# A change to a kernel

A Trainium2 kernel in raw Bass. Each change is traced through the code before it is run; then its result is given, and at the end why.

## The inputs

From the reference program:

~~~python
D_MODEL = 1024
BATCH = 1
SEQ = 256
DEPTH = 2
DEC_BATCH = 8
DEC_SEQ = 4
PAST_LEN = 256
PAGE_SIZE = 128
N_HEADS = 8
HEAD_DIM = D_MODEL // N_HEADS
IDX_HEADS = 8
IDX_DIM = 64
IDX_TOPK = 256
IDX_QBLOCK = 64
ATTN_SCALE = HEAD_DIM ** -0.5
ATTN_SPLITS = (N_HEADS * HEAD_DIM,
               2 * N_HEADS * HEAD_DIM,
               3 * N_HEADS * HEAD_DIM,
               3 * N_HEADS * HEAD_DIM + IDX_HEADS * IDX_DIM,
               3 * N_HEADS * HEAD_DIM + IDX_HEADS * IDX_DIM + IDX_DIM)
ATTN_IN = 3 * N_HEADS * HEAD_DIM + IDX_HEADS * IDX_DIM + IDX_DIM + IDX_HEADS
GM_CHUNK = 128
GM_WIDTH = D_MODEL
GM_GROUPS = 8
GM_GROUP_DIM = GM_WIDTH // GM_GROUPS
D_FF = 2816
N_EXPERTS = 8
TOP_K_EXPERTS = 2
D_FF_EXPERT = 3584
N_ATTN_LAYERS = (DEPTH + 1) // 2
N_GMLP_LAYERS = DEPTH // 2
EPS = 1e-6
NEG = -1e30
kernel_name = 'dsa_gmlp_hybrid_step'
~~~

The reference program's inputs, by name, type and shape:

~~~text
x_prompt: float32 [1, 256, 1024]
x_sample: float32 [8, 4, 1024]
cache_k: float32 [1, 20, 128, 8, 128]
cache_v: float32 [1, 20, 128, 8, 128]
cache_kidx: float32 [1, 20, 128, 64]
page_table: int32 [8, 2]
norm_mix: float32 [2, 1024]
norm_ffn: float32 [2, 1024]
attn_w_in: float32 [1, 1024, 3656]
attn_g_q: float32 [1, 128]
attn_g_k: float32 [1, 128]
attn_g_kidx: float32 [1, 64]
attn_w_out: float32 [1, 1024, 1024]
gm_w_in: float32 [1, 1024, 2048]
gm_ln_g: float32 [1, 1024]
gm_ln_b: float32 [1, 1024]
gm_w_s: float32 [1, 8, 128, 128]
gm_b_s: float32 [1, 8, 128]
gm_w_out: float32 [1, 1024, 1024]
ffn_w_gate: float32 [1, 1024, 2816]
ffn_w_up: float32 [1, 1024, 2816]
ffn_w_down: float32 [1, 2816, 1024]
moe_w_router: float32 [1, 1024, 8]
moe_w_gate: float32 [1, 8, 1024, 3584]
moe_w_up: float32 [1, 8, 1024, 3584]
moe_w_down: float32 [1, 8, 3584, 1024]
~~~

## The kernel

This version passes the check below. Parts that the changes do not touch are left out, as marked.

~~~python
import itertools
from contextlib import ExitStack
import concourse.bass as bass
from concourse import mybir
from concourse.alu_op_type import AluOpType as ALU
F32 = mybir.dt.float32
F32R = mybir.dt.float32r
I32 = mybir.dt.int32
ACT = mybir.ActivationFunctionType
AX = mybir.AxisListType
P = 128
D = 1024
# ... lines 13 to 15 left out
NS = NSEQ * TS
T = NP + NS
ROWS = [P, P, NS]
H, HD = 8, 128
# ... lines 20 to 26 left out
E = 8
CH = 512
NCH = DFE // CH
# ... lines 30 to 33 left out
MARK = -3e38
MARKED = -2e38
SCALE = HD ** -0.5
MAXBLK = (T + P - 1) // P
ITEMS = E * MAXBLK
FAR = 1000.0
V_AT = 11
QU = 4
WRING = 4
NV = 5
WD = 3
GATE, UP, DOWN = range(3)
# ... lines 46 to 56 left out
class Bank:
    def __init__(self, banks, full, freed):
        self.banks, self.full_sem, self.freed_sem = banks, full, freed
# ... lines 60 to 63 left out
    def ap(self, name):
        return self.banks[self.index[name] % len(self.banks)]
# ... lines 66 to 78 left out
def build(nc, a, out):
    ctx = ExitStack()
    def sem(name):
        return ctx.enter_context(nc.semaphore(name))
    def sb(name, shape, dt=F32, stack=None):
        return (stack or ctx).enter_context(nc.sbuf_tensor(name, shape, dt))
    def both(name, shape, stack=None):
        with ExitStack() as under:
            bits12 = sb(name + "_r", shape, F32R, stack=under)
        return sb(name, shape, stack=stack), bits12
# ... lines 89 to 105 left out
    iota = sb("iota", [P, P])
# ... lines 107 to 201 left out
    moe = ExitStack()
    wqh = sb("wqh", [P, NH, HALF], F32R, stack=moe)
    assert NH * HALF >= 2 * KD * T + 1024
    htok = sb("htok", [P, 5, D], F32R, stack=moe)
    sel = sb("sel", [P, 3, E], stack=moe)
    slot_of = sb("slot_of", [P, 3, ITEMS + 1], stack=moe)
    comb = sb("comb", [P, 3, ITEMS + 1], stack=moe)
    cnt_i = sb("cnt_i", [1, 1], I32, stack=moe)
    pick = sb("pick", [P, 3, P], F32R, stack=moe)
    pickT = sb("pickT", [P, 3 * P], F32R, stack=moe)
    xgh = sb("xgh", [P, KD, P], F32R, stack=moe)
    xgl = sb("xgl", [P, KD, P], F32R, stack=moe)
    ysb, ysbh = both("ysbh", [P, D], moe)
    xgr, ysbl = both("ysbl", [P, D], moe)
    heTh = sb("heTh", [P, CH], F32R, stack=moe)
    route = ExitStack()
    lg = sb("lg", [P, 3, 2 * E], stack=route)
    wk = sb("wk", [P, 3, 2 * E], stack=route)
    r8 = sb("r8", [P, 3, 8], stack=route)
    l8 = sb("l8", [P, 3, 8], stack=route)
    ex = sb("ex", [P, 3, E], stack=route)
    cden = sb("cden", [P, 3, 4], stack=route)
    pos = sb("pos", [P, 3, E], stack=route)
    cnt = sb("cnt", [P, 8], stack=route)
    route.close()
    heTl = sb("heTl", [P, CH], F32R, stack=moe)
    he = sb("he", [P, CH], stack=moe)
    xtok = sb("xtok", [P, 3, D], stack=moe)
    router_only = ExitStack()
    uT = sb("uT", [P, KD, T], stack=router_only)
    squares = sb("squares", [P, 3, CH], stack=router_only)
    wr = sb("wr", [P, KD, E], stack=router_only)
    wrg = sb("wrg", [P, KD, NS], stack=router_only)
# ... lines 235 to 250 stand in the diff
    a_full, a_act, a_dve = sem("a_full"), sem("a_act"), sem("a_dve")
    b_full, b_act, b_dve = sem("b_full"), sem("b_act"), sem("b_dve")
    A = Bank(banks[0:6], a_full, {"act": a_act, "dve": a_dve})
    B = Bank(banks[6:8], b_full, {"act": b_act, "dve": b_dve})
    w_in = [sem(f"w_in{i}") for i in range(RING)]
    x_in = [sem(f"x_in{i}") for i in range(3)]
    par_in, pt_in, kip_in, gm_in, wr_in, ws_in = (sem(n) for n in
        ("par_in", "pt_in", "kip_in", "gm_in", "wr_in", "ws_in"))
    const, zeros, chain, achain, pchain = (sem(n) for n in ("const", "zeros", "chain", "achain", "pchain"))
    sq_act, sq_dve, root, h_ready = (sem(n) for n in ("sq_act", "sq_dve", "root", "h_ready"))
    par_ok, kisq_ok, kiroot, kiT_ok, kip2_ok, kieps_ok = (sem(n) for n in ("par_ok", "kisq_ok", "kiroot", "kiT_ok", "kip2_ok", "kieps_ok"))
    hg_ready = sem("hg_ready")
    score_ok, masked, smask_ok, selw_ok = (sem(n) for n in ("score_ok", "masked", "smask_ok", "selw_ok"))
    qsq, qroot, qk_ok = (sem(n) for n in ("qsq", "qroot", "qk_ok"))
    neg_ok, exp_ok, p_ok = (sem(n) for n in ("neg_ok", "exp_ok", "p_ok"))
    kt_free, part_used = sem("kt_free"), sem("part_used")
    v_head, v_tail, v_used, o_used = (sem(n) for n in ("v_head", "v_tail", "v_used", "o_used"))
    pair_ok, stat_zero, stat_head = (sem(n) for n in ("pair_ok", "stat_zero", "stat_head"))
    qz_ok = sem("qz_ok")
    stored, kv_stored = sem("stored"), sem("kv_stored")
    ln_ok, lnroot, ws_ok, wsS_ok = (sem(n) for n in ("ln_ok", "lnroot", "ws_ok", "wsS_ok"))
    mk_ok, mix_ok, ln_bad = (sem(n) for n in ("mk_ok", "mix_ok", "ln_bad"))
    moe_zero, neg_m1, ex_ok, sel_ok, items_ok = (sem(n) for n in ("moe_zero", "neg_m1", "ex_ok", "sel_ok", "items_ok"))
    d_head, d_tail, p_tail, d_used = (sem(n) for n in ("d_head", "d_tail", "p_tail", "d_used"))
    h_head, h_tail, hh_head, hh_tail = (sem(n) for n in ("h_head", "h_tail", "hh_head", "hh_tail"))
    q_head, q_tail, q_used = sem("q_head"), sem("q_tail"), sem("q_used")
    usq_ok, usum_ok, r_ok, rk_ok, silu_ok, prod_ok, gelu_ok = (sem(n) for n in
        ("usq_ok", "usum_ok", "r_ok", "rk_ok", "silu_ok", "prod_ok", "gelu_ok"))
    late_ok = sem("late_ok")
    y_half = sem("y_half")
    hs_ok = sem("hs_ok")
    ss_zero, ss_ok, ssum_ok, rroot, uT_ok, wrg_ok = (sem(n) for n in
# ... lines 283 to 292 stand in the diff
    SCORES = {3 + g: g for g in range(6)}
    NU = 6
    unit_tile = [0, 0, 1, 1, 1, 1]
    unit_heads = [range(0, 4), range(4, 8), range(0, 2), range(2, 4), range(4, 6), range(6, 8)]
# ... lines 297 to 324 left out
    for half in range(2):
# ... lines 326 to 328 left out
        for half in range(2):
# ... lines 330 to 365 left out
    for half in range(2):
# ... lines 367 to 386 left out
        for half in range(2):
# ... lines 388 to 409 left out
        last = min(4 * i + 3, NFB - 1)
        stream += [(("fg", i), A.full(("fg", last))), (("fu", i), A.full(("fu", last)))]
    for half in range(2):
        for part in range(3):
# ... lines 414 to 428 left out
    for half in range(2):
# ... lines 430 to 433 left out
    for half in range(2):
        for part in range(3):
            quarters += [(("fd", half, part), "rows", q) for q in range(min(8, NFB - 8 * part) // 2)]
    for half in range(2):
# ... lines 438 to 460 left out
    def of_pair(g, pg, e, part, bank=None):
# ... lines 462 to 478 left out
        return htok[NS * low:NS * low + NS, 4, :]
    def half_of(g, h, ring=ring):
        return ring[expert_slot(g)][:, HALF * h:HALF * h + HALF]
    def place(kind, c, h=1):
# ... lines 483 to 490 stand in the diff
    BASE = {q_used: U0, q_tail: U0, y_out: 2}
    def start_counters(engine, *sems):
        for s in sems:
            engine.sem_inc(s, BASE[s])
# ... lines 495 to 513 left out
    def _(sp):
# ... lines 515 to 518 left out
        for n, (name, _) in enumerate(stream):
# ... lines 520 to 523 left out
            if n == 3:
                sp.wait_ge(pt_in, 16)
                for j in range(NSEQ * PAGES):
                    pg = sp.value_load(pt_i[0:1, j:j + 1], min_val=0, max_val=n_pool - 1)
                    sp.dma_start(kip[:, j, 0, :], a["cache_kidx"][0][bass.ds(pg, 1), :, :].rearrange("o s d -> (o s) d"))\
# ... lines 529 to 600 left out
    def _(pool):
        done = [0]
        def link(ins):
            done[0] += 1
            ins.then_inc(pchain, 1)
            pool.wait_ge(pchain, done[0])
# ... lines 607 to 610 left out
        def select(t, op, fill, base, pattern, cm):
            return nc.gpsimd.affine_select(out=t, in_=t, compare_op=op, fill=fill, base=base, pattern=pattern,
                                           channel_multiplier=cm)
# ... lines 614 to 630 left out
        select(vmask3[:], ALU.is_ge, 0.0, TS - 1, [[0, TS], [TS, NSEQ]], -1).then_inc(const, 1)
        pool.wait_ge(kip_in, 16 * NSEQ * PAGES)
        nc.gpsimd.tensor_copy(kip[:, :, 1, :], kip[:, :, 0, :]).then_inc(kip2_ok, 1)
        def tail_of(n):
            pool.wait_ge(d_head, n + 1)
            nc.gpsimd.tensor_tensor(in_tile(n, ring_r), in_tile(n), its_heads(n).bitcast(F32), ALU.subtract)\
# ... lines 637 to 640 left out
        select(sc0[:], ALU.is_ge, NEG, 0, [[-1, P]], 1)
        select(sc1[:], ALU.is_ge, NEG, P, [[-1, NP]], 1).then_inc(masked, 1)
# ... lines 643 to 651 left out
        select(sc0[:], ALU.is_ge, NEG, 0, [[-1, P]], 1)
        select(sc1[:], ALU.is_ge, NEG, P, [[-1, NP]], 1).then_inc(masked, 1)
# ... lines 654 to 656 left out
        for part in range(2):
# ... lines 658 to 660 left out
        pool.sem_inc(pair_ok, 1)
# ... lines 662 to 664 left out
        pool.wait_ge(*A.freed(("wst", 1)))
        select(wsT[:], ALU.is_ge, 0.0, 0, [[0, 8], [1, P]], -1).then_inc(ws_ok, 1)
        memsets((upper[:], 1.0))
        select(upper[:], ALU.is_ge, 0.0, -1, [[1, P]], -1)
        nc.gpsimd.iota(iota[:], [[1, P]], base=0, channel_multiplier=0, allow_small_or_imprecise_dtypes=True)
# ... lines 670 to 683 stand in the diff
            for blk in range(1, MAXBLK):
                last = nc.gpsimd.tensor_scalar(slot_of[0:r, m, E * blk:E * blk + E], pos[0:r, m, :], -FAR - P * blk, None, ALU.add)
        link(last)
        nc.gpsimd.tensor_copy(slot_of[NS:2 * NS, 2, E:ITEMS], slot_of[0:NS, 2, E:ITEMS]).then_inc(late_ok, 1)
        pool.wait_ge(hoh_ok, 6)
        for m in range(3):
            pool.dma_start(x_rows[P * m + P:P * m + P + ROWS[m], :], token_rows(m, 0).bitcast(F32)).then_inc(x_set, 16)
        pool.dma_start(x_rows[0:P, :], token_rows(0, 0).bitcast(F32)).then_inc(xg_in, 16)
        pool.wait_ge(*A.freed(("ho", 2, 1)))
        pool.wait_ge(x_set, 16 * 3)
        for m in range(3):
            pool.dma_start(x_rows[P * m + P:P * m + P + ROWS[m], :], token_rows(m, 1).bitcast(F32), accum_op=ALU.add)\
                .then_inc(x_set, 16)
        pool.wait_ge(*A.freed(("xo", 2, 1)))
# ... lines 698 to 720 stand in the diff
        for m in range(3):
            pool.dma_start(xtok[0:ROWS[m], m, :], z_rows[P * m + P:P * m + P + ROWS[m], :]).then_inc(xtok_in, 16)
    @block.scalar
    def _(act):
        nonlocal N_STORED
        done = [0]
        def link(ins):
            done[0] += 1
            ins.then_inc(achain, 1)
            act.wait_ge(achain, done[0])
        def copy(dst, src):
            return nc.scalar.activation(dst, src, ACT.Copy)
        def store(dst, src):
            nonlocal N_STORED
            N_STORED += 1
            act.dma_start(dst, src).then_inc(stored, 16)
        split = [0]
        def heads_before(stop):
            while split[0] < stop:
                n = split[0]
                act.wait_ge(*arrived_at[quarters[n][0]])
                ahead, first = (WRING, 0) if n < F0 else (WD, F0)
                if n >= first + ahead:
                    act.wait_ge(d_used, n - ahead + 1)
# ... lines 745 to 750 left out
        start_counters(act, y_out)
        act.dma_start(xin[:, 0, :], x_prompt[0:P, :]).then_inc(x_in[0], 16)
        for r, w in enumerate((a["norm_mix"][0], a["norm_ffn"][0], a["norm_mix"][1], a["norm_ffn"][1])):
# ... lines 754 to 758 left out
        def raw_heads(n, name, chunks, dst):
# ... lines 760 to 795 left out
        nc.scalar.activation(rt[:], B.ap("kissq")[:, 0:T], ACT.Sqrt, scale=1.0 / P).then_inc(b_act, 1)
        def take_indexer(n):
# ... lines 798 to 806 left out
            elif n in SCORES:
# ... lines 808 to 810 left out
                nc.scalar.activation(rl[:, g, :], A.ap(("is", g))[:], ACT.Relu, scale=ID ** -0.5).then_inc(a_act, 1)
# ... lines 812 to 814 left out
        for n in range(17):
# ... lines 816 to 821 left out
            if n >= 1:
# ... lines 823 to 826 left out
                nc.scalar.activation(rt2[:, j % 2, :], B.ap(("qkn", j))[:, 0:T], ACT.Sqrt, bias=epst[:, 0:1],
                                     scale=1.0 / HD).then_inc(b_act, 1)
# ... lines 829 to 944 left out
        nc.scalar.activation(rk[0:NS, 2:3], sums[0:NS, T + 2 * E:T + 2 * E + 1], ACT.Sqrt, bias=epst[0:NS, 0:1],
                             scale=1.0 / D)
        nc.scalar.activation(rt[:], sums[:, 0:T], ACT.Sqrt, bias=epst[:, 0:1], scale=1.0 / D).then_inc(b_act, 1)
        for half in range(2):
            heads_before(GV0 + QU * half + QU + WD)
            for m in range(3):
# ... lines 951 to 953 left out
                nc.scalar.activation(gv[0:r, m, CH * half:CH * half + CH], A.ap(("gv", m, half))[0:r, :], ACT.Gelu,
                                     scale=rk[0:r, m:m + 1]).then_inc(a_act, 1)
# ... lines 956 to 978 left out
        for m in range(KD):
            heads_before(min(GO0 + m + 1 + WD, GO0 + KD))
            act.wait_ge(*A.freed(("go", m)))
            nc.scalar.activation(uT[:, m, :], xT[:, m, :], ACT.Copy, scale=gT[:, 24 + m:25 + m]).then_inc(uT_ok, 1)
# ... lines 983 to 991 left out
        nc.scalar.activation(rtok[:, 0:3], ss[:, 0, 0:3], ACT.Sqrt, bias=epst[:, 0:1], scale=1.0 / D).then_inc(rroot, 1)
# ... lines 993 to 996 left out
        for m in range(3):
            for half in range(2):
                act.wait_ge(*A.full(("ho", m, half)))
                r = ROWS[m]
                nc.scalar.activation(token_rows(m, 0)[:, CH * half:CH * half + CH], A.ap(("ho", m, half))[0:r, :], ACT.Copy,
                                     scale=rtok[0:r, m:m + 1]).then_inc(hoh_ok, 1)
        GA_BANK = [banks[7], banks[1]]
        def take_rows(n, bank, half):
            act.wait_ge(ro_full, n)
# ... lines 1006 to 1014 left out
        def silu(i, c):
            nc.scalar.activation(he[:], banks[c % NCH % 2][:], ACT.Silu).then_inc(sg_ok, 1)
        def take_heT(i, c, dst):
            act.wait_ge(t_full, i * NCH + (c + 1))
            copy(dst, banks[6][:]).then_inc(heTh_ok, 1)
# ... lines 1020 to 1022 left out
        act.wait_ge(moe_zero, 1)
        for half in range(2):
            take_rows(half + 1, banks[6 + half], half)
        for half in range(2):
            act.wait_ge(ga_full, half + 1)
            take_gathered(banks[6 + half], half)
# ... lines 1029 to 1038 left out
        last_item = act.value_load(cnt_i[0:1, 0:1], min_val=E - 1, max_val=ITEMS - 1)
        def act_body(i, tiles):
            halves = 2 * len(tiles)
            last = tiles is LAST
            for p in range(3, halves if last else halves + 3):
                head(i, HPRO + p)
                kind, c = BODY[p // 2 % PER_ITEM]
                if p < halves and tiles[p // 2][0] == DOWN and (p % 2 == 0 or tiles[p // 2] == LAST[-1] and last):
# ... lines 1047 to 1049 left out
                    if c < NCH - 1 or not last:
                        act.wait_ge(*after_half(i, place(GATE, c + 1)))
                        silu(i, c + 1)
                if p == TURN_PICK + 2 and last:
                    act.wait_ge(pg_full, 1)
                    copy(pickT[:, 0:T], banks[7][:, 0:T]).then_inc(pickT_ok, 1)
                if p in TAKE and not last:
                    half = TAKE[p]
                    act.wait_ge(*after_half(i, place(UP, NCH - 1, half)))
                    act.wait_ge(ga_full, i * 2 + (half + 3))
# ... lines 1060 to 1066 stand in the diff
                if last and half == 0:
                    act.wait_ge(y_half, 1)
                elif last:
                    act.wait_ge(*after_half(i, halves - 1))
# ... lines 1071 to 1077 stand in the diff
        act_body(last_item, LAST)
        for k in range(6):
            m, part = k % 3, slice(CH * (k // 3), CH * (k // 3) + CH)
            act.wait_ge(sc_ok, k + 1)
            store(rows_of(o_y, m)[:, part], xtok[0:ROWS[m], m, part])
        act.wait_ge(stored, 16 * N_STORED)
    @block.vector
    def _(dve):
        v = nc.vector
        done = [0]
        def link(ins):
            done[0] += 1
            ins.then_inc(chain, 1)
            dve.wait_ge(chain, done[0])
        split, turned = [F0], [KD]
        def tails_before(stop):
            while split[0] < stop:
                n = split[0]
                dve.wait_ge(d_head, n + 1)
                v.tensor_tensor(in_tile(n, ring_r), in_tile(n), its_heads(n).bitcast(F32), ALU.subtract)\
                 .then_inc(d_tail, 1)
                split[0] += 1
        def h_tail_of(c):
            turned[0] += 1
            dve.wait_ge(h_head, turned[0])
            v.tensor_tensor(hL_r[:, c, :], hL[:, c, :], hT_r[:, c, :].bitcast(F32), ALU.subtract).then_inc(h_tail, 1)
        def raw_tail(n, m, heads):
            turned[0] += 1
            dve.wait_ge(h_head, turned[0])
            v.scalar_tensor_tensor(out=hL_r[:, m, :], in0=xT[:, m, :], scalar=gT[:, 8 * n + m:8 * n + m + 1],
                                   in1=heads[:, m, :].bitcast(F32), op0=ALU.mult, op1=ALU.subtract).then_inc(h_tail, 1)
# ... lines 1109 to 1118 left out
        for c in range(KD):
# ... lines 1120 to 1122 left out
            v.tensor_scalar(hE[:, c, :], A.ap(("xt", c))[:, 0:T], gT[:, c:c + 1], None, ALU.mult).then_inc(hg_ready, 1)
# ... lines 1124 to 1148 left out
        for c in range(KD):
            v.tensor_tensor(hN[:, c, :], hE[:, c, :], rt[:], ALU.mult).then_inc(h_ready, 1)
# ... lines 1151 to 1155 left out
        v.tensor_scalar(wiT[:], A.ap("wi")[0:IH, 64:64 + NS], IH ** -0.5, None, ALU.mult).then_inc(a_dve, 1)
        dve.wait_ge(*A.full("ki"))
        for c in range(KD):
            dve.wait_ge(h_head, c + 1)
            v.tensor_tensor(hE_r[:, c, :], hN[:, c, :], hT_r[:, c, :].bitcast(F32), ALU.subtract).then_inc(h_tail, 1)
        dve.wait_ge(*B.freed("kissq"))
        link(v.reciprocal(rt[:], rt[:]))
        v.scalar_tensor_tensor(out=kiT[:], in0=A.ap("ki")[:, 0:T], scalar=gT[:, 34:35], in1=rt[:],
                               op0=ALU.mult, op1=ALU.mult).then_inc(a_dve, 1)
# ... lines 1165 to 1167 left out
        v.tensor_tensor(selw[:, 1, :], selm[:, 1, :], A.ap("wrep")[:, 0:NS], ALU.mult).then_inc(a_dve, 1)
# ... lines 1169 to 1195 left out
        def rounds():
# ... lines 1197 to 1209 left out
            v.tensor_scalar(sc0[:], sc0[:], MARKED, NEG, ALU.is_gt, ALU.mult).then_inc(smask_ok, 1)
            v.tensor_scalar(sc1[:], sc1[:], MARKED, NEG, ALU.is_gt, ALU.mult).then_inc(smask_ok, 1)
# ... lines 1212 to 1221 left out
        for n in range(16):
            dve.wait_ge(*B.freed(("qkn", n)))
            link(v.reciprocal(rt2[:, n % 2, :], rt2[:, n % 2, :]))
            dst, g = (qT, 32) if n < 8 else (kT, 33)
            v.scalar_tensor_tensor(out=dst[:, n % 8, :], in0=A.ap(("qk", n))[:, 0:T], scalar=gT[:, g:g + 1],
                                   in1=rt2[:, n % 2, :], op0=ALU.mult, op1=ALU.mult).then_inc(a_dve, 1)
# ... lines 1228 to 1236 left out
        for name, dst in (("v", tok), ("kt", ktok)):
            for m in range(3):
                r = ROWS[m]
                dve.wait_ge(*A.full((name, m, 1)))
                v.tensor_copy(dst[0:r, m, CH:D], A.ap((name, m, 1))[0:r, :]).then_inc(a_dve, 1)
# ... lines 1242 to 1253 left out
        def softmax_out(u, rows, nh, w, half):
            dve.wait_ge(exp_ok, u + 1)
            link(v.reciprocal(st[0:rows, 2 * (u % 2) + 1, 4:4 + nh], st[0:rows, 2 * (u % 2) + 1, 0:nh]))
            v.tensor_tensor(half, half, st[0:rows, 2 * (u % 2) + 1, 4:4 + nh].unsqueeze(2).broadcast_to([rows, nh, w]),
                            ALU.mult).then_inc(p_ok, 1)
# ... lines 1259 to 1330 left out
        for f in range(NFB):
# ... lines 1332 to 1334 left out
            v.tensor_tensor(sg[:, f % 2, :], A.ap(("fg", f))[:, 0:T], rt[:], ALU.mult).then_inc(a_dve, 1)
# ... lines 1336 to 1339 left out
            v.tensor_tensor(hhl[:, f, :], A.ap(("fu", f))[:, 0:T], rt[:], ALU.mult).then_inc(a_dve, 1)
            dve.wait_ge(*A.freed(("fu", f)))
            dve.wait_ge(silu_ok, f + 1)
            v.tensor_tensor(hhl[:, f, :], hhl[:, f, :], sg[:, f % 2, :], ALU.mult).then_inc(prod_ok, 1)
# ... lines 1344 to 1346 left out
        for half in range(2):
# ... lines 1348 to 1362 left out
        v.tensor_tensor(wrg[:, :, 0:E], wr[:], gT[:, 24:32].unsqueeze(2).broadcast_to([P, KD, E]), ALU.mult).then_inc(wrg_ok, 1)
# ... lines 1364 to 1387 left out
        for c in range(KD):
            dve.wait_ge(*A.full(("gu", c)))
            v.tensor_tensor(gu[:, c, :], A.ap(("gu", c))[:, 0:T], rt[:], ALU.mult).then_inc(a_dve, 1)
# ... lines 1391 to 1405 left out
        for g in range(8):
# ... lines 1407 to 1416 left out
            v.tensor_tensor(hL[:, g, :], hL[:, g, :], gu[:, g, :], ALU.mult).then_inc(mix_ok, 1)
# ... lines 1418 to 1430 left out
        dve.wait_ge(moe_zero, 1)
        dve.wait_ge(*B.full("rt"))
        for m in range(3):
            r = ROWS[m]
            last = v.tensor_scalar(lg[0:r, m, 0:E], B.ap("rt")[0:r, E * m:E * m + E], rtok[0:r, m:m + 1], None, ALU.mult)
        last.then_inc(b_dve, 1)
        dve.wait_ge(*B.freed("rt"))
        for m in range(3):
            last = v.max(r8[0:ROWS[m], m, :], lg[0:ROWS[m], m, 0:E])
        link(last)
        for m in range(3):
            last = v.tensor_copy(l8[0:ROWS[m], m, 0:2], r8[0:ROWS[m], m, 0:2])
        link(last)
        for m in range(3):
            r = ROWS[m]
            last = v.match_replace(wk[0:r, m, :], l8[0:r, m, :], lg[0:r, m, :], MARK)
        link(last)
        for m in range(3):
            last = v.tensor_scalar(sel[0:ROWS[m], m, :], wk[0:ROWS[m], m, 0:E], MARKED, None, ALU.is_lt)
        last.then_inc(sel_ok, 1)
        dve.wait_ge(sel_ok, 1)
        def minus(dst, src, head):
            return v.tensor_tensor(dst, src, head.bitcast(F32), ALU.subtract)
        for m in range(3):
            for half in range(2):
                r, part = ROWS[m], slice(CH * half, CH * half + CH)
                dve.wait_ge(hoh_ok, 2 * m + half + 1)
                v.scalar_tensor_tensor(out=token_rows(m, 1)[:, part], in0=A.ap(("ho", m, half))[0:r, :],
                                       scalar=rtok[0:r, m:m + 1], in1=token_rows(m, 0)[:, part].bitcast(F32),
                                       op0=ALU.mult, op1=ALU.subtract).then_inc(a_dve, 1)
        def combine():
            dve.wait_ge(ex_ok, 3)
            v.reciprocal(cden[:, 0:2, 2:3], cden[:, 0:2, 1:2])
            link(v.reciprocal(cden[0:NS, 2, 2:3], cden[0:NS, 2, 1:2]))
            for m in range(3):
                r = ROWS[m]
# ... lines 1467 to 1473 stand in the diff
        v.tensor_copy(pos[0:NS, 2, :], A.ap("pos")[0:NS, 2 * E:3 * E]).then_inc(a_dve, 1)
        dve.wait_ge(*A.freed("pos"))
        for m in range(3):
            r = ROWS[m]
            last = v.scalar_tensor_tensor(out=pos[0:r, m, :], in0=pos[0:r, m, :], scalar=FAR, in1=sel[0:r, m, :],
                                          op0=ALU.add, op1=ALU.mult)
        link(last)
        for m in range(3):
            last = v.tensor_scalar(slot_of[0:ROWS[m], m, 0:E], pos[0:ROWS[m], m, :], -FAR, None, ALU.add)
        link(last)
        link(v.tensor_copy(slot_of[NS:2 * NS, 2, 0:E], slot_of[0:NS, 2, 0:E]))
        def picks(item):
            for m in range(3):
                r = P
                last = v.tensor_scalar(pick[0:r, m, :], iota[0:r, :], slot_of[0:r, m, bass.ds(item, 1)], None,
                                       ALU.is_equal)
            return last
        picks(0).then_inc(pick_ok, 1)
        for m in range(3):
            r = ROWS[m]
            v.tensor_scalar(cden[0:r, m, 0:1], r8[0:r, m, 0:1], -1.0, None, ALU.mult)
            last = v.tensor_scalar(ex[0:r, m, :], sel[0:r, m, :], 1.0, -NEG, ALU.subtract, ALU.mult)
        link(last)
        for m in range(3):
            r = ROWS[m]
            v.tensor_tensor(ex[0:r, m, :], ex[0:r, m, :], lg[0:r, m, 0:E], ALU.add).then_inc(neg_m1, 1)
        link(v.tensor_reduce(r8[0:1, 0, 0:1], cnt[0:1, 0:E], AX.X, ALU.max))
        link(v.tensor_scalar(r8[0:1, 0, 1:2], r8[0:1, 0, 0:1], float(P), float(E), ALU.is_gt, ALU.mult))
        link(v.tensor_scalar(r8[0:1, 0, 2:3], r8[0:1, 0, 0:1], float(2 * P), float(E), ALU.is_gt, ALU.mult))
        link(v.tensor_tensor(r8[0:1, 0, 3:4], r8[0:1, 0, 1:2], r8[0:1, 0, 2:3], ALU.add))
# ... lines 1504 to 1513 stand in the diff
            x = xtok[0:ROWS[m], m, CH * half:CH * half + CH]
            v.scalar_tensor_tensor(out=x, in0=bank[0:ROWS[m], :], scalar=comb[0:ROWS[m], m, bass.ds(i, 1)],
                                   in1=x, op0=ALU.mult, op1=ALU.add).then_inc(sc_ok, 1)
        def tail(i, n):
            dve.wait_ge(q_head, i * HI + (n + 1))
            minus(lo_buf(n), half_of(n // 2, n % 2), hi_buf(n)).then_inc(q_tail, 1)
        def gathered_tails(bank, half, n):
            dve.wait_ge(xgh_ok, n)
            part = slice(4 * half, 4 * half + 4)
            minus(xgl[:, part, :], bank[:].rearrange("p (k s) -> p k s", k=4), xgh[:, part, :]).then_inc(xg_ok, 1)
        def hidden(i, c):
            dve.wait_ge(sg_ok, i * NCH + (c + 1))
            v.tensor_tensor(he[:], he[:], banks[2 + c % NCH % 2][:], ALU.mult).then_inc(he_ok, 1)
        def heT_tails(i, c, low, high):
            dve.wait_ge(heTh_ok, i * NCH + (c + 1))
            minus(low, banks[6][:], high).then_inc(heT_ok, 1)
        tail(0, 0)
        for half in range(2):
            gathered_tails(banks[6 + half], half, half + 1)
# ... lines 1533 to 1539 left out
        def dve_body(i, tiles):
            halves = 2 * len(tiles)
            last = tiles is LAST
            for p in range(3, halves if last else halves + 3):
                ends = last and p == halves - 2
                if ends:
                    dve.wait_ge(*after_half(i, place(UP, NCH - 1)))
                    hidden(i, NCH - 1)
                tail(i, HPRO + p)
                if p < halves and tiles[p // 2][0] == DOWN:
                    c = tiles[p // 2][1]
                    if p % 2 == (1 if last and c == NCH - 1 else 0):
                        heT_tails(i, c, *((heTl2, heTh2) if last and c == NCH - 1 else (heTl[:], heTh[:])))
# ... lines 1553 to 1571 stand in the diff
                part = slice(CH * half, CH * half + CH)
# ... lines 1573 to 1585 stand in the diff
        dve.wait_ge(xtok_in, 16 * 3)
        for k in range(6):
            add_back(last_item + 1, k, banks[END_BANK[k]])
    @block.tensor
    def _(pe):
        mm = nc.tensor.matmul
        tr = nc.tensor.transpose
        def weights(name):
            pe.wait_ge(*arrived_at[name])
        def sum_of_squares(n):
# ... lines 1596 to 1599 left out
            if n == 2:
                for m in range(3):
                    r = ROWS[m]
                    last = mm(bank[0:r, T + E * m:T + E * m + E], rt[:, P * m:P * m + r], ones[:, 0:E],
# ... lines 1604 to 1640 left out
        def project_tokens_split(name, half, n0, tails, seen=None):
# ... lines 1642 to 1768 left out
        for half in range(2):
# ... lines 1770 to 1907 left out
        for half in range(2):
# ... lines 1909 to 1928 left out
        for half in range(2):
# ... lines 1930 to 1991 left out
        for m in range(3):
            r = ROWS[m]
            last = mm(B.ap("rt")[0:r, E * m:E * m + E], lgT[:, P * m:P * m + r], sum4[:, 0:E], start=True, stop=True)
# ... lines 1995 to 2000 left out
        for m in range(4):
            r = ROWS[m] if m < 3 else P
            parts = list(range(min(m, 2) + 1)) if m < 3 else [0, 1, 2]
            for k in parts:
                kr = ROWS[k]
                left = upper[0:kr, 0:r] if k == m else ones[0:kr, 0:r]
                last = mm(A.ap("pos")[0:r, E * m:E * m + E], left, sel[0:kr, k, :], start=(k == 0), stop=(k == parts[-1]))
        last.then_inc(a_full, 1)
        def gather_rows(half, bank):
            part = slice(CH * half, CH * half + CH)
            for m in range(2):
                for low in range(2):
                    mm(bank[:], pick[:, m, :], token_rows(m, low)[:, part], start=(m == 0 and low == 0), stop=False)
            last = mm(bank[:], pick[:, 2, :], htok[:, 4, part], start=False, stop=True)
            last.then_inc(ro_full, 1)
# ... lines 2016 to 2018 left out
                last = tr(bank[:, P * j:P * j + P], xgr[:, P * c:P * c + P], ident[:])
            last.then_inc(ga_full, 1)
        def scatter(k, bank):
            m, half = k % 3, k // 3
# ... lines 2023 to 2032 stand in the diff
            w_h, w_l = hi_buf(n), lo_buf(n)
            if kind != DOWN:
                bank = banks[2 * kind + c % NCH % 2][:]
                for j in range(4):
                    k, part = 4 * h + j, slice(CH * j, CH * j + CH)
# ... lines 2038 to 2040 left out
            else:
# ... lines 2042 to 2045 left out
                for j, k in steps:
                    left = slice(P * (2 * h + j), P * (2 * h + j) + P)
                    first, final = c == 0 and h == 0 and j == 0, c == NCH - 1 and h == 1 and j == 1
                    part = slice(1024 * j + CH * k, 1024 * j + CH * k + CH)
                    bank = banks[4 + k][:]
                    mm(bank, x_h[:, left], w_h[:, part], start=first, stop=False)
# ... lines 2052 to 2056 left out
        def turn(i, c):
            pe.wait_ge(he_ok, i * NCH + (c + 1))
            for j in range(4):
                last = tr(banks[6][:, P * j:P * j + P], he[:, P * j:P * j + P], ident[:])
            last.then_inc(t_full, 1)
        A.room(pe, "spare")
        pe.wait_ge(moe_zero, 1)
        spare(A.ap("spare"), pickT[:, 0:P], ysbh[:, 0:CH], 10)
        pe.wait_ge(*A.freed(("ho", 2, 1)))
        pe.wait_ge(pick_ok, 1)
        pe.wait_ge(*B.freed("rt"))
        for half in range(2):
            gather_rows(half, banks[6 + half])
        for half in range(2):
            pe.wait_ge(xgr_ok, half + 1)
            turn_rows(half, banks[6 + half])
        spare(A.ap("spare"), pickT[:, 0:P], ysbh[:, 0:CH], 5)
# ... lines 2074 to 2078 left out
        last_item = pe.value_load(cnt_i[0:1, 0:1], min_val=E - 1, max_val=ITEMS - 1)
        def pe_body(i, tiles):
            last = tiles is LAST
            for p in range(2 * len(tiles)):
                kind, c = tiles[p // 2]
                if p % 2 and kind == DOWN and c == NCH - 2 and last:
                    turn(i, NCH - 1)
                if p % 2 == 0:
# ... lines 2087 to 2092 left out
                    elif kind == UP:
                        turn(i, c - 1)
                    if kind == DOWN:
                        pe.wait_ge(heT_ok, i * NCH + (c + 1))
                        if c == 0:
                            pe.wait_ge(y_out, i * 2 + 2)
# ... lines 2099 to 2112 stand in the diff
                    piece.then_inc(pg_full, 1)
                if p in TURN_ROWS and not last:
                    half = TURN_ROWS[p]
                    if half == 0:
                        pe.wait_ge(xg_in, i * 16 + 32)
                    else:
                        pe.wait_ge(sg_ok, i * NCH + 6)
                    turn_rows(half, (banks[7], banks[1])[half])
# ... lines 2121 to 2124 left out
        for k in range(6):
            pe.wait_ge(y_ok, k // 3 + 1)
            scatter(k, banks[END_BANK[k]])
# ... lines 2128 to 2139 left out
def kernel(**inputs):
# ... lines 2141 to 2146 left out
    for name in INS:
        x = np.ascontiguousarray(inputs[name])
        arrays[f"in_{name}"] = x
        ins[name] = nc.dram_tensor(f"in_{name}", x.shape, mybir.dt.from_np(x.dtype), kind="ExternalInput").ap()
# ... lines 2151 to 2156 left out
~~~

## The check

Each version is built for the chip and then run in the instruction-level simulator with its race detector on. The run must end, and the outputs must be finite and agree with the reference within bounds. A version can fail by a data race, a semaphore race, a deadlock, NaN or inf, wrong values, a read of memory that it has not written, or a refusal by the build. The simulator fills memory that was never written with NaN and refuses most reads of bytes that still belong to an earlier tile.

## Change 1, to the kernel above

~~~diff
--- before.py
+++ after.py
@@ -235,16 +235,19 @@
     lgT = sb("lgT", [P, T], stack=router_only)
     router_only.close()
     wql = sb("wql", [P, NH, HALF], F32R, stack=moe)
-    comb2 = sb("comb2", [P, ITEMS, 3, 2], F32R, stack=moe)
-    wcol = sb("wcol", [P, 3, 4], F32R, stack=moe)
-    ids = sb("ids", [P, 4], stack=moe)
-    dump = sb("dump", [P, 1], stack=moe)
-    w_slot = sb("w_slot", [P, 2], stack=moe)
-    idx_from = sb("idx_from", [P, 1], I32, stack=moe)
-    idx_to = sb("idx_to", [P, 1], I32, stack=moe)
+    empty = sb("empty", [P, ITEMS, 2], I32, stack=moe)
+    entry = sb("entry", [P, 3, 2, 2], I32, stack=moe)
+    flat = sb("flat", [P, 3, E], stack=moe)
+    ahead = sb("ahead", [P, 3, E], stack=moe)
+    mine = sb("mine", [P, 3, 2, 2, E], stack=moe)
+    first = sb("first", [P, 3, E], stack=moe)
+    row_at = sb("row_at", [P, 3, 2], I32, stack=moe)
+    slots_from = sb("slots_from", [P, 2], I32, stack=moe)
+    slots_to = sb("slots_to", [P, 2], I32, stack=moe)
     ss = sb("ss", [P, 2, 4], stack=moe)
     rtok = sb("rtok", [P, 4], stack=moe)
     moe.close()
+    slot_rows = nc.dram_tensor("slot_rows", [ITEMS * P, 2], I32).ap()
     x_rows = nc.dram_tensor("x_rows", [T + P, D], F32).ap()
     z_rows = nc.dram_tensor("z_rows", [T + P, D], F32).ap()
     banks = [ctx.enter_context(nc.psum_tensor(f"bank{i}", [P, 512], F32)) for i in range(8)]
@@ -283,10 +286,10 @@
         ("ss_zero", "ss_ok", "ssum_ok", "rroot", "uT_ok", "wrg_ok"))
     t_full, pg_full, ga_full, sc_full = (sem(n) for n in ("t_full", "pg_full", "ga_full", "sc_full"))
     ro_full, xgr_ok = sem("ro_full"), sem("xgr_ok")
-    wcol_zero, wcol_ok, ix_full, to_ok, from_ok, w_ok, y_out = (sem(n) for n in
-        ("wcol_zero", "wcol_ok", "ix_full", "to_ok", "from_ok", "w_ok", "y_out"))
+    comb_ok, table_set, table_in, from_in, to_in, y_out = (sem(n) for n in
+        ("comb_ok", "table_set", "table_in", "from_in", "to_in", "y_out"))
     x_set, z_set, xg_in, z_in, xtok_in = (sem(n) for n in ("x_set", "z_set", "xg_in", "z_in", "xtok_in"))
-    gathers, scatters = sem("gathers"), sem("scatters")
+    gathers, scatters, looks = sem("gathers"), sem("scatters"), sem("looks")
     heTh_ok, xgh_ok, hoh_ok, yh_ok = (sem(n) for n in ("heTh_ok", "xgh_ok", "hoh_ok", "yh_ok"))
     sg_ok, he_ok, heT_ok, xg_ok, pickT_ok, y_ok, pick_ok, sc_ok = (sem(n) for n in
         ("sg_ok", "he_ok", "heT_ok", "xg_ok", "pickT_ok", "y_ok", "pick_ok", "sc_ok"))
@@ -483,8 +486,7 @@
         return 2 * BODY.index((kind, c)) + h
     def after_half(i, p):
         return q_used, i * HI + (U0 + HPRO + p + 1)
-    SLOTS_OF = place(DOWN, 0)
-    NEXT_OF = place(DOWN, 1)
+    LAST_PICK = place(DOWN, 0)
     TURN_PICK = place(DOWN, 2)
     TURN_ROWS = {place(DOWN, 4): 0, place(GATE, 6): 1}
     TAKE = {place(DOWN, 5): 0, place(GATE, NCH, 0): 1}
@@ -670,14 +672,22 @@
         nc.gpsimd.memset(ss[:], 0.0).then_inc(ss_zero, 1)
         pool.wait_ge(stored, 16 * 4)
         pool.wait_ge(*A.freed(("go", KD - 1)))
-        nc.gpsimd.iota(ids[:, 0:3], [[P, 3]], base=P, channel_multiplier=1, allow_small_or_imprecise_dtypes=True)
-        nc.gpsimd.iota(dump[:], [[1, 1]], base=0, channel_multiplier=1, allow_small_or_imprecise_dtypes=True)
-        nc.gpsimd.memset(wcol[:].bitcast(F32), 0.0)
-        for t, v in ((slot_of, -FAR), (comb, 0.0), (lg, MARK), (l8, MARK), (pickT, 0.0), (ysbh, 0.0)):
+        nc.gpsimd.memset(empty[:].bitcast(F32), 0.0)
+        nc.gpsimd.iota(first[:], [[0, 3], [P, E]], base=0, channel_multiplier=0, allow_small_or_imprecise_dtypes=True)
+        for t, v in ((slot_of, -FAR), (comb, 0.0), (sel, 0.0), (lg, MARK), (l8, MARK), (pickT, 0.0), (ysbh, 0.0)):
             last = nc.gpsimd.memset(t[:] if t.dtype == F32 else t[:].bitcast(F32), v)
         link(last)
         last = nc.gpsimd.memset(htok[2 * NS:P, 4, :].bitcast(F32), 0.0)
         last.then_inc(moe_zero, 1)
+        pool.wait_ge(moe_zero, 1)
+        nc.gpsimd.iota(empty[:, :, 0], [[0, ITEMS]], base=0, channel_multiplier=1)
+        for choice in range(2):
+            last = nc.gpsimd.iota(entry[:, :, choice, 0], [[P, 3]], base=P, channel_multiplier=1)
+        link(last)
+        for q in range(4):
+            part = slice(q * ITEMS // 4, (q + 1) * ITEMS // 4)
+            pool.dma_start(slot_rows.rearrange("(i p) c -> p i c", p=P)[:, part, :], empty[:, part, :])\
+                .then_inc(table_set, 16)
         pool.wait_ge(items_ok, 1)
         for m in range(3):
             r = ROWS[m]
@@ -698,23 +708,68 @@
         for m in range(3):
             pool.dma_start(z_rows[P * m + P:P * m + P + ROWS[m], :], xtok[0:ROWS[m], m, :]).then_inc(z_set, 16)
         pool.dma_start(z_rows[0:P, :], xtok[:, 0, :]).then_inc(z_in, 16)
+        pool.wait_ge(late_ok, 1)
+        def two(dst, a_, b_, op):
+            link(nc.gpsimd.tensor_tensor(dst, a_, b_, op))
+        slot0, weight, chosen = slot_of[:, :, 0:E], comb[:, :, 1:1 + E], sel[:].bitcast(F32)
+        link(nc.gpsimd.tensor_scalar(flat[:], slot0, float(P), float((E - 1) * P), ALU.is_ge, ALU.mult))
+        two(first[:], first[:], flat[:], ALU.add)
+        link(nc.gpsimd.tensor_scalar(flat[:], slot0, float(2 * P), float((E - 1) * P), ALU.is_ge, ALU.mult))
+        two(first[:], first[:], flat[:], ALU.add)
+        two(first[:], first[:], slot0, ALU.add)
+        so_far = [chosen, flat[:], ahead[:]]
+        for turn, n in enumerate((1, 2)):
+            nc.gpsimd.tensor_copy(so_far[turn + 1][:, :, 0:n], so_far[turn][:, :, 0:n])
+            two(so_far[turn + 1][:, :, n:E], so_far[turn][:, :, n:E], so_far[turn][:, :, 0:E - n], ALU.add)
+        nc.gpsimd.tensor_copy(flat[:, :, 0:4], ahead[:, :, 0:4])
+        two(flat[:, :, 4:E], ahead[:, :, 4:E], ahead[:, :, 0:4], ALU.add)
+        link(nc.gpsimd.tensor_scalar(ahead[:], flat[:], 1.5, 1.0, ALU.is_lt, ALU.mult))
+        two(mine[:, :, 0, 0, :], ahead[:], chosen, ALU.mult)
+        two(mine[:, :, 1, 0, :], chosen, mine[:, :, 0, 0, :], ALU.subtract)
+        pool.wait_ge(comb_ok, 1)
+        for choice in range(2):
+            two(mine[:, :, choice, 1, :], mine[:, :, choice, 0, :], weight, ALU.mult)
+            two(mine[:, :, choice, 0, :], mine[:, :, choice, 0, :], first[:], ALU.mult)
+        parts = mine[:].rearrange("p m c k e -> p (m c k) e")
+        for n in (4, 2, 1):
+            two(parts[:, :, 0:n], parts[:, :, 0:n], parts[:, :, n:2 * n], ALU.add)
+        nc.gpsimd.tensor_copy(row_at[:], mine[:, :, :, 0, 0])
+        link(nc.gpsimd.tensor_copy(entry[:, :, :, 1].bitcast(F32), mine[:, :, :, 1, 0]))
+        pool.wait_ge(table_set, 16 * 4)
+        for m in range(3):
+            for choice in range(2):
+                pool.sem_inc(looks, 1)
+                pool.indirect_dma_start(
+                    out=slot_rows, in_=entry[0:ROWS[m], m, choice, :], in_offset=None,
+                    out_offset=bass.IndirectOffsetOnAxis(ap=row_at[0:ROWS[m], m, choice:choice + 1], axis=0))\
+                    .then_inc(table_in, 16)
         pool.wait_ge(x_set, 16 * 6)
         pool.wait_ge(xg_in, 16)
         pool.wait_ge(z_set, 16 * 3)
         pool.wait_ge(z_in, 16)
+        pool.wait_ge(table_in, 16 * 6)
         pool.wait_ge(items_ok, 1)
         last_item = pool.value_load(cnt_i[0:1, 0:1], min_val=E - 1, max_val=ITEMS - 1)
+        slots_of_item = slot_rows.rearrange("(i p) c -> i p c", p=P)
+        def look_up(dst, item, landed):
+            pool.sem_inc(looks, 1)
+            pool.dma_start(dst[:], slots_of_item[bass.ds(item, 1), :, :].rearrange("o p c -> (o p) c"))\
+                .then_inc(landed, 16)
         with pool.Fori(0, last_item) as i:
-            pool.wait_ge(from_ok, i + 1)
+            pool.wait_ge(xg_in, i * 16 + 16)
+            look_up(slots_from, i + 1, from_in)
+            pool.wait_ge(from_in, i * 16 + 16)
             pool.wait_ge(ga_full, i * 2 + 2)
             pool.sem_inc(gathers, 1)
             pool.indirect_dma_start(out=xgr[:], out_offset=None, in_=x_rows,
-                                    in_offset=bass.IndirectOffsetOnAxis(ap=idx_from[:, 0:1], axis=0)).then_inc(xg_in, 16)
-            pool.wait_ge(to_ok, i + 1)
+                                    in_offset=bass.IndirectOffsetOnAxis(ap=slots_from[:, 0:1], axis=0)).then_inc(xg_in, 16)
+            pool.wait_ge(z_in, i * 16 + 16)
+            pool.wait_ge(y_out, i * 2 + 2)
+            look_up(slots_to, i, to_in)
+            pool.wait_ge(to_in, i * 16 + 16)
             pool.wait_ge(y_out, i * 2 + 4)
-            pool.wait_ge(z_in, i * 16 + 16)
             pool.sem_inc(scatters, 1)
-            pool.indirect_dma_start(out=z_rows, out_offset=bass.IndirectOffsetOnAxis(ap=idx_to[:, 0:1], axis=0),
+            pool.indirect_dma_start(out=z_rows, out_offset=bass.IndirectOffsetOnAxis(ap=slots_to[:, 0:1], axis=0),
                                     in_=ysb[:], in_offset=None, compute_op=ALU.add).then_inc(z_in, 16)
         pool.wait_ge(z_in, last_item * 16 + 16)
         pool.sem_inc(scatters, 1)
@@ -1060,7 +1115,7 @@
                     take_gathered(GA_BANK[half], half)
             if not last:
                 act.wait_ge(*after_half(i, halves - 1))
-                act.wait_ge(w_ok, i + 1)
+                act.wait_ge(to_in, i * 16 + 16)
             act.wait_ge(z_in, i * 16 + 16)
             for half in range(2):
                 part = slice(CH * half, CH * half + CH)
@@ -1071,7 +1126,8 @@
                 if last:
                     copy(ysbh[:, part], banks[4 + half][:]).then_inc(yh_ok, 1)
                 else:
-                    nc.scalar.activation(ysb[:, part], banks[4 + half][:], ACT.Copy, scale=w_slot[:, 0:1])\
+                    nc.scalar.activation(ysb[:, part], banks[4 + half][:], ACT.Copy,
+                                         scale=slots_to[:, 1:2].bitcast(F32))\
                         .then_inc(y_out, 1)
         with act.Fori(0, last_item) as i:
             act_body(i, BODY)
@@ -1467,7 +1523,7 @@
                 last = v.tensor_scalar(comb[0:r, m, 1:1 + ITEMS].rearrange("p (b e) -> p b e", e=E),
                                        ex[0:r, m, :].unsqueeze(1).broadcast_to([r, MAXBLK, E]),
                                        cden[0:r, m, 2:3], None, ALU.mult)
-            link(last)
+            last.then_inc(comb_ok, 1)
         dve.wait_ge(*A.full("pos"))
         v.tensor_copy(cnt[:, 0:E], A.ap("pos")[:, 3 * E:4 * E])
         v.tensor_copy(pos[:, 0:2, :], A.ap("pos")[:, 0:2 * E].rearrange("p (m e) -> p m e", m=2))
@@ -1504,10 +1560,6 @@
         v.tensor_scalar(cnt_i[0:1, 0:1], r8[0:1, 0, 3:4], float(E - 1), None, ALU.add).then_inc(items_ok, 1)
         dve.wait_ge(items_ok, 1)
         last_item = dve.value_load(cnt_i[0:1, 0:1], min_val=E - 1, max_val=ITEMS - 1)
-        def weights_of(item):
-            return v.tensor_copy(wcol[:, :, 1:3], comb2[:, bass.ds(item, 1), :, :].rearrange("p i m c -> p (i m) c"))
-        def row_numbers(dst, c):
-            return v.tensor_tensor(dst[:, 0:1], banks[7][:, c:c + 1], dump[:, 0:1], ALU.max)
         def add_back(i, k, bank):
             m, half = k % 3, k // 3
             dve.wait_ge(sc_full, k + 1)
@@ -1553,19 +1605,9 @@
                 if p % 6 == 0 and p >= 6 and not ends:
                     dve.wait_ge(*after_half(i, place(UP, p // 6)))
                     hidden(i, p // 6)
-                if p == SLOTS_OF + 2 and not last:
-                    dve.wait_ge(ix_full, i * 2 + 1)
-                    dve.wait_ge(z_in, i * 16 + 16)
-                    row_numbers(idx_to, 0).then_inc(to_ok, 1)
-                    dve.wait_ge(y_out, i * 2 + 2)
-                    v.tensor_scalar(w_slot[:, 0:1], banks[7][:, 1:2], banks[7][:, 2:3], None, ALU.add)\
-                        .then_inc(w_ok, 1)
-                    picks(i + 1).then_inc(pick_ok, 1)
-                if p == NEXT_OF + 2 and not last:
-                    dve.wait_ge(ix_full, i * 2 + 2)
-                    dve.wait_ge(xg_in, i * 16 + 16)
-                    row_numbers(idx_from, 4).then_inc(from_ok, 1)
-                    weights_of(i + 1).then_inc(wcol_ok, 1)
+                if p == LAST_PICK and last:
+                    dve.wait_ge(ro_full, 2)
+                    picks(i).then_inc(pick_ok, 1)
                 if p in TAKE and not last:
                     gathered_tails(GA_BANK[TAKE[p]], TAKE[p], i * 2 + (TAKE[p] + 3))
             for half in range(2 if last else 0):
@@ -1573,13 +1615,8 @@
                 dve.wait_ge(yh_ok, half + 1)
                 minus(ysbl[:, part], banks[4 + half][:], ysbh[:, part]).then_inc(y_ok, 1)
         GA_BANK = [banks[7], banks[1]]
-        v.tensor_copy(wcol[:, 0:2, 0:1].rearrange("p m c -> p (m c)"), ids[:, 0:2])
-        v.tensor_copy(wcol[0:NS, 2, 0:1], ids[0:NS, 2:3])
-        weights = comb[:, :, 1:ITEMS + 1].rearrange("p m i -> p i m")
-        link(v.tensor_copy(comb2[:, :, :, 0], weights))
-        link(v.tensor_tensor(comb2[:, :, :, 1], weights, comb2[:, :, :, 0].bitcast(F32), ALU.subtract))
-        weights_of(0).then_inc(wcol_ok, 1)
         dve.wait_ge(late_ok, 1)
+        dve.wait_ge(comb_ok, 1)
         with dve.Fori(0, last_item) as i:
             dve_body(i, BODY)
         dve_body(last_item, LAST)
@@ -2023,10 +2060,6 @@
             part, left = slice(CH * half, CH * half + CH), pickT[:, P * m:P * m + P]
             mm(bank[:], left, ysbh[:, part], start=True, stop=False)
             mm(bank[:], left, ysbl[:, part], start=False, stop=True).then_inc(sc_full, 1)
-        def numbers(c):
-            for m in range(3):
-                last = mm(banks[7][:, c:c + 4], pick[:, m, :], wcol[:, m, :], start=(m == 0), stop=(m == 2))
-            last.then_inc(ix_full, 1)
         def half_tile(i, n, kind, c, last_item=False):
             h = n % 2
             pe.wait_ge(q_tail, i * HI + (U0 + n + 1))
@@ -2099,14 +2132,8 @@
                 elif kind == GATE and c == NCH:
                     pe.wait_ge(xg_ok, i * 2 + 4)
                 half_tile(i, HPRO + p, kind, c, last)
-                if p == SLOTS_OF and not last:
-                    pe.wait_ge(wcol_ok, i + 1)
-                    pe.wait_ge(pick_ok, i + 1)
-                    numbers(0)
-                if p == NEXT_OF and not last:
-                    pe.wait_ge(pick_ok, i + 2)
-                    numbers(4)
                 if p == TURN_PICK and last:
+                    pe.wait_ge(pick_ok, 2)
                     for m in range(3):
                         r = ROWS[m]
                         piece = tr(banks[7][:, P * m:P * m + r], pick[0:r, m, :].bitcast(F32), ident[0:r, 0:r])
~~~

### Trace

1. The hunks, in order.
 - SBUF: `comb2, wcol, ids, dump, w_slot, idx_from, idx_to` go. `empty, entry, flat, ahead, mine, first, row_at, slots_from, slots_to` come, and DRAM `slot_rows`.
 - Semaphores: seven names go (`y_out` among them) and `comb_ok, table_set, table_in, from_in, to_in, y_out, looks` come.
 - `SLOTS_OF/NEXT_OF` become `LAST_PICK`.
 - Pool: zero `sel`, fill `empty`, `entry`, `first`, send the table to DRAM; later compute rows and weights, six indirect scatters; the loop looks up its slots by DMA.
 - ACT: waits `to_in`, scales by `slots_to[:, 1:2]`.
 - DVE: `comb_ok` replaces a link; the `banks[7]` row-number code goes; `picks` runs once more, in the last body.
 - PE: `numbers` goes; `pick_ok` 2 is awaited before the last transpose.

2. Space and counts. T = 256 + 32 = 288, MAXBLK = 3, ITEMS = 24. New bytes: empty 192, entry 48, flat, ahead and first 96 each, mine 384, row_at 24, slots 16, in all 952 against 660 before. The tensors' own bytes grow by about 300 per partition, and the semaphore count is unchanged. `ss` and `rtok` move; what lies under them is in left-out lines.

3. Are the early writes ordered? `empty` and `first` are written after `pool.wait_ge(*A.freed(("go", KD - 1)))`, where the old `ids` and `wcol` were. `sel` is zeroed before `moe_zero`; DVE waits `moe_zero` before it writes `sel`, so no write crosses the memset. In rows 32 to 127 of m=2 `sel` stays 0, which the later whole-partition reads need.

4. The table. After `link(last)` and `moe_zero`, `empty[:, :, 0]` becomes p and column 1 stays 0. `entry[:, :, choice, 0]` becomes 128 + 128m + p, the row of that token in `x_rows`. `link(last)` covers both iotas, since the second comes later on the same queue and each Q7 core works on its own partitions. Four DMAs of 6 items each cover 24 × 128 rows; `table_set` 64 is the full total, so no partial count passes.

5. Row arithmetic. `first` = 128e + 896·(slot ≥ 128) + 896·(slot ≥ 256) + slot. For e=3, slot 130: 384 + 896 + 130 = 1410. Item 8·1 + 3 = 11, offset 2, gives 11·128 + 2 = 1410. It agrees. An unselected slot is −1000, finite, and is later multiplied by 0.

6. Prefix sums. Round n=1: `flat[0]=chosen[0]`, the rest adds neighbours. n=2: `ahead[0:2]` is copied, the rest adds from two back. Then `flat[4:E] = ahead[4:E] + ahead[0:4]`. That is an inclusive prefix. With experts 2 and 5 chosen, the prefix is 1 at 2 and 2 at 5, so `< 1.5` keeps 2 and the difference gives 5. Question: is each unlinked `tensor_copy` visible to the next reader? The linked op after it completes behind it on the Pool's strict FIFO, and the partitions are the same core's own. It is.

7. `mine` before first read. All four [choice, k] planes are written before `parts` folds by 4, 2, 1. `weight` is read after `pool.wait_ge(comb_ok, 1)`; `comb` was zeroed, and `combine` increments on its last write. `slot_of` block 0 comes from DVE ahead of `items_ok`, which Pool has awaited. `row_at` is at most 3071, exact in fp32; the fp32-to-I32 copy and the bitcast of `entry` are 4-byte to 4-byte. Operands are all SBUF, which GpSimd may use.

8. The scatters. Each uses rows `0:ROWS[m]`; a (token, choice) owns a unique row, so no index repeats within one DMA, as the Trainium skill's DMA page requires. Six run at once on one DRAM tensor. Do they collide? Rows of different experts differ in item, rows of one expert in slot; the writes are disjoint 8-byte rows. Whether the race detector takes the actual rows or the whole tensor is not printed; by the bytes there is no conflict. `table_in` 96 is awaited before any lookup.

9. Loop, Pool side. `xg_in` is 16 at the start. i=0: wait 16, look up item 1, `from_in` 16, `ga_full` 2 (prologue), gather, `xg_in` 32. i=1: wait 32, so the gather that reads `slots_from` has ended before it is overwritten. Last trip: i = last_item−1 looks up item last_item ≤ 23, in bounds. For `slots_to`: `z_in` i·16+16 closes the earlier scatter's reads, and `y_out` i·2+2 closes ACT's scale reads (base 2, two per trip). `to_in` reaches i·16+16, ACT then writes `ysb`, `y_out` i·2+4 releases the scatter.

10. Cycle? PE's `turn_rows` waits `xg_in` i·16+32, which depends on the lookup and the previous trip's `ga_full` only. ACT's end waits `to_in`, which depends on the previous trip's `y_out` and `z_in`. No edge returns within a trip.

11. Removed waits. `banks[7]` loses `numbers`. Its remaining writers are `turn_rows(0)` and the last transpose. PE waits `xg_ok` i·2+4 at GATE NCH, after ACT's `xgh_ok` and DVE's subtraction, so bank 7 has been read before the next write. DVE's lost `xg_in` wait mattered for `ysbl`, which shares bytes with `xgr`; the chain gather, `xg_in`, PE, `ga_full`, ACT, `xgh_ok`, DVE still orders them.

12. Last pick. DVE waits `ro_full` 2, both prologue gathers, before rewriting `pick`. It then raises `pick_ok` to 2. PE waits 2 at `TURN_PICK`, two DOWN tiles later than `LAST_PICK`, so DVE is not held by that PE wait. `late_ok` is awaited before the loop, so all 24 columns of `slot_of` are written. `add_back` reads `comb` after `comb_ok`.

13. Values. An empty slot reads row p of the dump region and has weight 0, so its scatter adds 0 to `z_rows[p]`; occupied slots use rows ≥ 128. Scale `slots_to[:, 1:2].bitcast(F32)` is a [P,1] fp32 SBUF operand for ACTIVATE.

14. Forecast. No certain fault was found. The riskiest new access is the overwrite of `slots_to` while ACT or the scatter may read it; `pool.wait_ge(z_in, i * 16 + 16)` and `pool.wait_ge(y_out, i * 2 + 2)` close it. What remains is the detector's view of six concurrent scatters and the shifted addresses of `ss` and `rtok`. A pass is the likelier result.

Verdict before the run: it passes the check (chance of passing: 75 in 100).

### Result

The version passed the check. It also gave the right result on a Trainium2 chip.

## Why change 1 passed

A near version failed with a data race:

~~~text
RaceCondition: Single-core race (core 0)
WRITE(heTl) without proper synchronization with prior op READ(cden) which is DVE instruction #634, but this WRITE is only synchronized with DVE instructions through #631.
Prior Instruction I-4348 : DVE TensorScalarPtr out=[dt.float32@comb_set+51:[[75, 32], [1, 24]]] in=[dt.float32@ex_set+16:[[24, 32], [0, 3], [1, 8]], dt.float32@cden_set+10:[[12, 32], [1, 1]]] op0=AluOpType.mult reverse0=False op1=AluOpType.bypass reverse1=False apply_transpose=False is_tensor_scalar_addr=False is_scalar_tensor_tensor=False is_tensor_tensor_scan=False negate_second_output=False  update:S[comb_ok]++1
[cut]
~~~

From that version to this one:

~~~diff
--- before.py
+++ after.py
@@ -1617,4 +1617,5 @@
         GA_BANK = [banks[7], banks[1]]
         dve.wait_ge(late_ok, 1)
+        dve.wait_ge(comb_ok, 1)
         with dve.Fori(0, last_item) as i:
             dve_body(i, BODY)
~~~

The easiest break is a lost same-engine wait. `combine` ends by reading `ex` and `cden`; that last `tensor_scalar` used to end in `link(last)`, which made DVE wait for its own completion. The change writes `last.then_inc(comb_ok, 1)`, which holds nobody by itself.

`ex` and `cden` belong to the `route` stack. `route.close()` comes just before `heTl = sb("heTl", ...)`, so `heTl` reuses bytes of that stack. DVE writes `heTl` in the item loop through `heT_tails`.

The near version lacks only `dve.wait_ge(comb_ok, 1)` before the loop. Its message names the pair: the write of `heTl` against the read of `cden` by DVE instruction #634, the one with `update:S[comb_ok]++1`, while the write is synchronized with DVE only through #631.

`dve.wait_ge(late_ok, 1)` did not cover #634. Likely `combine` is called after the `items_ok` instruction from which Pool reaches `late_ok`; the call is in a left-out line.

The deciding rule comes from the message: the detector asks for proper synchronization even between two DVE instructions, where the later one writes bytes that the earlier one reads. In the passing version the `comb_ok` wait gives it. What the near version would do on a chip is not run.

The trace in hindsight. Steps 7 and 12 came nearest: Pool waits for `comb_ok` before reading `comb`, and "`add_back` reads `comb` after `comb_ok`". Neither saw that the same DVE wait guards the bytes of `cden` under `heTl`, so the main risk closed without its reason; step 14 named `slots_to` instead.

Step 10, "depends on the lookup and the previous trip's `ga_full` only": the Pool queue also puts the gather behind the previous scatter and its `y_out` wait, which is i·2+2 for trip i. No cycle follows.

Step 11, "Its remaining writers are `turn_rows(0)` and the last transpose": `gather_rows(1, banks[7])` and `turn_rows(1, banks[7])` write it before the loop. The same step says that DVE's lost `xg_in` wait "mattered for `ysbl`". At i·16+16 that wait covered only the gather of the previous trip, so it kept `idx_from` from being overwritten under that gather, and `idx_from` is gone; the last gather raises `xg_in` beyond that count. The chain that the step names does order `ysbl`.

The result settles the doubts about six scatters and the shifted `ss` and `rtok`. Step 12's tile order rests on the left-out `BODY`.

To carry over. When a change replaces a self-wait such as `link(last)` by a plain increment for another engine, check which later writes on the issuing engine reuse the bytes that instruction reads, including tensors allocated after a closed stack.
